# A change to a kernel

A Trainium2 kernel in Tile. Each change is traced through the code before it is run; then its result is given, and at the end why.

## The inputs

From the reference program:

~~~python
D_MODEL = 1024
BATCH = 1
SEQ = 512
DEPTH = 1
DEC_BATCH = 1
DEC_SEQ = 32
PAST_LEN = 1024
CHUNK = 64
D_HEAD = 64
H_A = 6
H_B = 6
H_M = 4
D_A = H_A * D_HEAD
D_B = H_B * D_HEAD
D_M = H_M * D_HEAD
D_MIX = D_A + D_B + D_M
A_LEFT_CHUNKS = 8
A_WINDOW = A_LEFT_CHUNKS * CHUNK
REL_CLIP = 256
H_IDX = 8
D_IDX = 32
TOPK_MAX = 256
N_MEM = 256
Q_BLOCK = 128
ROPE_THETA = 10000.0
EPS = 1e-6
ATTN_SCALE = D_HEAD ** -0.5
COL_SIZES = (D_A, D_A, D_A, D_A, D_B, D_B, D_B, D_B, D_M, D_M, H_IDX * D_IDX, D_IDX, H_IDX)
IN_COLS = sum(COL_SIZES)
kernel_name = 'hymba_chunk_band_dsa_memory_step'
_drawn_inputs = setup_inputs
def setup_inputs(seed: int = 0) -> dict:
    key = jax.random.key(seed)
    ks = jax.random.split(key, 18)
    nrm = lambda k, shape, scale=1.0: jax.random.normal(k, shape, jnp.float32) * scale
    a_rows = min(A_WINDOW, PAST_LEN)
    return {
        'x_prompt': nrm(ks[0], (BATCH, SEQ, D_MODEL)),
        'x_sample': nrm(ks[1], (DEC_BATCH, DEC_SEQ, D_MODEL)),
        'mem_prompt': nrm(ks[2], (BATCH, N_MEM, D_MODEL)),
        'cache_a_k': nrm(ks[3], (DEPTH, DEC_BATCH, a_rows, H_A, D_HEAD)),
        'cache_a_v': nrm(ks[4], (DEPTH, DEC_BATCH, a_rows, H_A, D_HEAD)),
        'cache_b_k': nrm(ks[5], (DEPTH, DEC_BATCH, PAST_LEN, H_B, D_HEAD)),
        'cache_b_v': nrm(ks[6], (DEPTH, DEC_BATCH, PAST_LEN, H_B, D_HEAD)),
        'cache_b_kidx': nrm(ks[7], (DEPTH, DEC_BATCH, PAST_LEN, D_IDX)),
        'cache_mem_k': nrm(ks[8], (DEPTH, DEC_BATCH, N_MEM, H_M, D_HEAD)),
        'cache_mem_v': nrm(ks[9], (DEPTH, DEC_BATCH, N_MEM, H_M, D_HEAD)),
        'norm_mix_g': 1.0 + nrm(ks[10], (DEPTH, D_MODEL), 0.02),
        'w_in': nrm(ks[11], (DEPTH, D_MODEL, IN_COLS), D_MODEL ** -0.5),
        'rel_bias_a': nrm(ks[12], (DEPTH, H_A, 2 * REL_CLIP + 1), 0.1),
        'norm_mem_g': 1.0 + nrm(ks[13], (DEPTH, D_MODEL), 0.02),
        'w_mem_kv': nrm(ks[14], (DEPTH, D_MODEL, 2 * D_M), D_MODEL ** -0.5),
        'w_out': nrm(ks[15], (DEPTH, D_MIX, D_MODEL), D_MIX ** -0.5),
        'norm_final_g': 1.0 + nrm(ks[16], (D_MODEL,), 0.02),
    }
def setup_inputs(seed=0):
    import zlib
    import numpy as np
    out = dict(_drawn_inputs(seed))
    spreads = {}
    factors = {'cache_a_k': 2.917,
     'norm_mix_g': 2.881,
     'rel_bias_a': 8.0,
     'norm_mem_g': 2.729,
     'norm_final_g': 2.857}
    for name, (base, spread) in spreads.items():
        noise = np.random.default_rng([zlib.crc32(name.encode()), seed]).standard_normal(out[name].shape)
        drawn = base * np.exp(spread * noise) if base else spread * noise
        out[name] = __import__('jax').numpy.asarray(drawn.astype(out[name].dtype))
    for name, factor in factors.items():
        out[name] = (out[name] * factor).astype(out[name].dtype)
    return out
~~~

## The kernel

This version passes the check below. Parts that the changes do not touch are left out, as marked.

~~~python
import heapq
from collections import deque
from contextlib import ExitStack
import concourse.bass as bass
import concourse.tile as tile
from concourse import mybir
from concourse.masks import make_identity
from concourse._compat import with_exitstack
F32 = mybir.dt.float32
F32R = mybir.dt.float32r
BF16 = mybir.dt.bfloat16
AF = mybir.ActivationFunctionType
# ... lines 13 to 15 left out
P = 128
# ... lines 17 to 19 left out
D = 1024
# ... lines 21 to 23 left out
NT = S // P
# ... lines 25 to 40 left out
class Op:
# ... lines 42 to 44 left out
        self.after = {}
    def enter(self, last):
        last.update(self.after)
# ... lines 48 to 65 left out
class Line:
    def __init__(self):
# ... lines 68 to 71 left out
        self.last = self.base.copy()
# ... lines 73 to 82 left out
    def cost(self, eng, op, outs, ins, kw):
# ... lines 84 to 104 left out
        if eng == "DVE":
            if op == "tensor_scalar" and chip and outs[0].dtype == F32 and "accum_out" not in kw:
                return 0.13 + n / 1920.0
            return (0.13 if op == "scalar_tensor_tensor" and chip else 0.07) + n / 960.0
        if eng == "ACT":
            t = 0.05 + 0.045 * bool(chip) + n / 1200.0 + (0.19 if "accum_out" in kw else 0)
# ... lines 111 to 117 left out
        if n == 1:
            return 0.57 if kw.get("op") == ALU.pow else 0.22
# ... lines 120 to 183 left out
    def op(self, eng, op, outs, ins, kw):
# ... lines 185 to 203 left out
        new = Op(eng, d, share, [(o, w) for o, w in deps.items()])
        for x in outs_:
            n, b = x.tensor.name, self.box(x)
            self.writes[n] = [e for e in self.writes[n]
                              if not all(q[0] <= p[0] and p[1] <= q[1] for p, q in zip(e[0], b))] + [(b, new)]
            self.reads[n] = {k: o for k, o in self.reads[n].items()
                             if not all(q[0] <= p[0] and p[1] <= q[1] for p, q in zip(k[0], b))}
        for x in ins_:
            self.reads[x.tensor.name][self.box(x), eng] = new
        for x in outs_ + ins_:
            self.users[x.tensor.name][eng] = new
# ... lines 215 to 218 left out
        self.queue[eng].append(new)
        if share and self.queue["POOL" if eng == "DVE" else "DVE"]:
            self.last = self.base.copy()
            self.events()
        else:
            self.begin(new, self.start(new))
    def start(self, o):
        t = self.last[o.eng]
        for j, written in o.deps:
            t = max(t, j.end + (self.lag(j.eng, o.eng) if written else 0.0 if j.eng == o.eng else self.lag(None, o.eng)))
        if o.share:
            t = max(t, self.last["DVE port" if o.eng == "POOL" else "POOL port"])
        return t
    def begin(self, o, t):
        last = self.last
        o.start = t
        if o.eng == "SP":
            o.end = max(t + 1.3, last["DMA"]) + o.d
            o.after = {"SP": t + 0.45, "DMA": o.end}
        else:
            d = o.d
            if o.eng == "PE":
                (self.window, self.busy, self.over, self.slow) = last["array"]
# ... lines 242 to 248 left out
        o.enter(last)
# ... lines 250 to 252 left out
        at = dict.fromkeys(self.queue, 0)
# ... lines 254 to 272 left out
    def at(self, *tiles):
        return When(lambda: max(self.had(x) for x in tiles), self.margin)
# ... lines 275 to 305 left out
    def run(self, quanta):
        for need in quanta:
            self.beside(lambda: max(self.had(x, "PE") for x in need))
    def wait(self, cond):
        while not cond():
            yield self.soon()
class Timed:
    def __init__(self, line, name, engine):
        self.line, self.name, self.engine = line, name, engine
    def __getattr__(self, op):
        fn = getattr(self.engine, op)
        def call(*args, **kw):
            out = kw["out"] if "out" in kw else args[0]
            outs = [out] + ([kw["accum_out"]] if "accum_out" in kw else [])
            if op == "activation":
                kw = dict(kw, func=args[2])
            ins = list(args if "out" in kw else args[1:]) + [x for n, x in kw.items() if n not in ("out", "accum_out")]
# ... lines 323 to 331 left out
        self.line, self.pool = line, pool
# ... lines 333 to 346 left out
def hybrid_step(ctx: ExitStack, tc: tile.TileContext, a: dict):
    ctx.enter_context(tc.manual_schedule())
    nc = tc.nc
    line = Line()
    V, G, A, PE, DMA = (Timed(line, n, e) for n, e in (("DVE", nc.vector), ("POOL", nc.gpsimd), ("ACT", nc.scalar),
                                                       ("PE", nc.tensor), ("SP", nc.sync)))
    def pool(stack, name, side):
        return Slots(line, stack.enter_context(tc.tile_pool(name=name, bufs=1, side=side, reuse_waits="tile")))
# ... lines 355 to 400 left out
    nhalf = cp.tile([P, 1], F32, name="nhalf")
# ... lines 402 to 422 left out
    def rounded(out, in_, scale=1.0):
        A.activation(out, in_, AF.Copy, scale=scale)
# ... lines 425 to 428 left out
    def scaled(out, in_, r):
        n = out.free_size()
        if line.clk["DVE"] + n / 960.0 <= line.clk["ACT"] + n / 1200.0:
            V.tensor_scalar(out, in_, r, None, op0=ALU.mult)
        else:
            A.activation(out, in_, AF.Copy, scale=r)
# ... lines 435 to 453 left out
    NATURAL = {"i": (QI, 296), "ka": (KA, 384), "va": (VA, 384), "kb": (KB, 384), "qb": (QB, 384), "vb": (VB, 384)}
    TURNED = {"qa": QA, "ga": GA, "qm": QM, "gm": GM, "gb": GB}
    for nm in ("i",) + EARLY + LATE:
        if nm in NATURAL:
            c0, n = NATURAL[nm]
            parties.append((nm, len(w_list), n))
            w_cols(w_in, c0, c0 + n)
        elif nm in ("mk", "mv"):
            c0 = 256 * (nm == "mv")
            w_cols(w_mem, c0, c0 + 256)
        else:
            c0 = TURNED[nm[:2]] + int(nm[2]) * P
            w_cols(w_in, c0, c0 + P, 4)
    n_in = len(w_list)
    for ks in (AM, B):
        for c0 in range(0, D, 512):
            for k in ks:
                w_cols(w_out, c0, c0 + 512, 1, k, k + 1)
# ... lines 472 to 500 left out
    def w_split():
        at = {}
        for i in range(len(w_list)):
# ... lines 504 to 539 left out
            tsub(V if i in WV else G, wl, raw, f(wh))
# ... lines 541 to 560 left out
    def sample_rows(nm, n, p):
# ... lines 562 to 567 left out
        if nm[0] == "v":
            G.memset(full[T:2 * T], 0.0)
            G.memset(full[2 * T:P], 0.0)
        A.copy(out, p[0:T, 0:n])
        for q in range(1, 4):
            yield max(line.at(out) - 0.2, line.idle(V) if nm[1:] == "b" else 0)
            V.tensor_tensor(out, p[q * T:(q + 1) * T, 0:n], out, op=ALU.add)
# ... lines 575 to 579 left out
        V.tensor_scalar(out, out, rs[0:T, NT:NT + 1], None, op0=ALU.mult)
# ... lines 581 to 585 left out
    def tokens(acc, xh, xl, w, c, t, c0, c1, first, last):
        wh, wl = w
        o = acc[:, c0:c1]
        for kk in range(2):
# ... lines 590 to 592 left out
            PE.matmul(o, h, wh[:, kk, c0:c1], start=first and kk == 0, stop=False)
            PE.matmul(o, l, wh[:, kk, c0:c1], start=False, stop=False)
            PE.matmul(o, h, wl[:, kk, c0:c1], start=False, stop=last and kk == 1)
# ... lines 596 to 617 left out
    def group_t(done, then=None):
# ... lines 619 to 622 left out
        for c in range(2):
            wh, wl = w_next()
            for kk in range(4):
                k = 4 * c + kk
                yield (wh, wl, xTh[c][:, kk, :], xTl[c][:, kk, :]) + (tuple(acc) if k == 0 else ())
                for w, x, first, last in ((wh, xTh, k == 0, False), (wh, xTl, False, False), (wl, xTh, False, k == NK - 1)):
                    for j in range(2):
                        PE.matmul(acc[j][:, 0:H], w[:, kk, :], x[c][:, kk, j * H:(j + 1) * H], start=first, stop=last)
# ... lines 631 to 670 left out
    def part(h, l, raw, g):
        A.activation(h, raw, AF.Copy, scale=g)
        yield line.at(h) - 0.2
        V.scalar_tensor_tensor(l, raw, g, f(h), op0=ALU.mult, op1=ALU.subtract)
    def x_split():
        for c in range(NK // 2):
# ... lines 677 to 684 left out
            G.tensor_tensor(xF[:, k, :], t[:, :, S:N], gT[0][:, k].unsqueeze(2).broadcast_to([P, 2, T]), op=ALU.mult)
# ... lines 686 to 693 left out
    def rows_load():
# ... lines 695 to 698 left out
        if i < 2:
            t = rp.tile([P, D], F32, tag="nat", name="nat", bufs=2)
        else:
            if i > NT + 1:
                yield from line.wait(lambda: all(i in met for i in range(4)))
            t = cp.tile([P, D], F32, tag=("ka", "va", "ysS", "rank", "gate0")[i - 2], name="nat")
        DMA.dma_start(t[:n], src[r0:r0 + n, :])
        rows_in.append(t)
    def norms():
        for i in range(NT + 1 + NM // P):
# ... lines 709 to 712 left out
            junk = (rp if i <= NT else cp).tile([P, D], BF16, tag="junk" if i <= NT else "q0", name="junk")
            A.activation(junk[:n], t[:n], AF.Square, scale=D ** -0.5, accum_out=ss[:n, i:i + 1])
            yield line.at(ss[:n, i:i + 1]) - 0.2
            V.tensor_scalar(ss[:n, i:i + 1], ss[:n, i:i + 1], EPS, None, op0=ALU.add)
            G.tensor_tensor(rs[:n, i:i + 1], ss[:n, i:i + 1], nhalf[:n], op=ALU.pow)
            normed.add(i)
# ... lines 719 to 734 left out
    line.until(lambda g=x_load(): next(g, 1) == 1)
    make_identity(nc, ident)
    G.memset(nhalf, -0.5)
    A.activation(m8[:, 0:1], nhalf, AF.Copy)
# ... lines 739 to 742 left out
        fill, line.warm = line.warm, None
# ... lines 744 to 746 left out
        line.warm = fill
    line.warm = warm
# ... lines 749 to 766 left out
    G.memset(mb0, 0.0)
    G.memset(mb0[0:64, 64:128], BIG)
# ... lines 769 to 774 left out
    def load_tables(d):
# ... lines 776 to 778 left out
        def scale():
            yield from line.wait(lambda: count["scored"] > 1)
            for t in range(NT):
                yield from line.wait(lambda: t in normed)
                for nm in (f"cos{d}", f"sin{d}"):
                    x = ctab[nm][:, t, :]
                    yield line.at(x, rs[:, t:t + 1])
                    G.tensor_scalar(x, x, rs[:, t:t + 1], None, op0=ALU.mult)
                over[d, t] = True
        if d == 64:
            line.spawn(scale())
    def rope(out, src, rows, nh, d, cos, sin, eng=None):
# ... lines 791 to 796 left out
        V.tensor_tensor(o2, v2, sv, op=ALU.mult)
        V.tensor_tensor(out, src.rearrange("p (h d) -> p h d", d=d), cos.unsqueeze(1).broadcast_to([rows, nh, d]),
                        op=ALU.mult)
        (eng or least(out, V, G)).tensor_tensor(out, t1[:rows, 0:n].rearrange("p (h d) -> p h d", d=d), out, op=ALU.add)
    def rope_s(x, rows, nh, d, cos, sin):
# ... lines 802 to 808 left out
        V.tensor_tensor(t1.rearrange("p (h s d) -> p h s d", s=2, d=h2), v2, sv, op=ALU.mult)
        yield line.idle(V)
        xv = x.rearrange("p (h d) -> p h d", d=d)
        V.tensor_tensor(xv, xv, cos.unsqueeze(1).broadcast_to([rows, nh, d]), op=ALU.mult)
        yield line.idle(V)
        V.tensor_tensor(x, t1, x, op=ALU.add)
        give(p)
    ident4 = rp.tile([P, T], F32, name="ident4")
    for r in range(0, P, T):
        G.tensor_copy(ident4[r:r + T], ident[r:r + T, r:r + T])
# ... lines 819 to 821 left out
    def i_done(t, acc):
# ... lines 823 to 825 left out
        if t > 0:
            A.activation(wI[:, t, :], acc[:, 288:296], AF.Copy, scale=1.0 / 16)
# ... lines 828 to 831 left out
        G.tensor_scalar(key, key, rs[:, t:t + 1], None, op0=ALU.mult)
        if t > 0:
            r = rs[:, t:t + 1]
            G.tensor_scalar(wI[:, t, :], wI[:, t, :], r, r, op0=ALU.mult, op1=ALU.mult)
        indexed.append(t)
    gw = rp.tile([P, NK, 32], F32, name="gw")
    def key_weights():
        for c in range(NK // 2):
# ... lines 840 to 842 left out
            G.tensor_tensor(gw[:, k, :], raws[c][:, :, 256:288], gT[0][:, k].unsqueeze(2).broadcast_to([P, 2, 32]),
                            op=ALU.mult)
# ... lines 845 to 885 left out
    line.run(index_group())
    line.warm = None
# ... lines 888 to 903 left out
        rows = dst.shape[0]
# ... lines 905 to 918 left out
    def picks():
        for t in range(1, NT):
# ... lines 921 to 926 left out
            V.tensor_scalar(y, y, 0.9 * TAKEN, BIG, op0=ALU.is_gt, op1=ALU.mult)
        over["picks"] = True
    def index_prompt():
# ... lines 930 to 942 left out
        for t in range(1, NT):
# ... lines 944 to 958 left out
            for h in range(8):
# ... lines 960 to 965 left out
                if h == 0:
                    V.tensor_scalar(y, r[:, 0:n], wI[:, t, 0:1], None, op0=ALU.mult)
                else:
                    V.scalar_tensor_tensor(y, r[:, 0:n], wI[:, t, h:h + 1], y, op0=ALU.mult, op1=ALU.add)
# ... lines 970 to 972 left out
    def index_sample():
# ... lines 974 to 984 left out
        for h in range(8):
            V.tensor_scalar(wsel[T * (h % 4):T * (h % 4 + 1), h // 4, :, :],
                            ident[0:T, 0:T].unsqueeze(1).broadcast_to([T, 4, T]), wS[:, h:h + 1], None, op0=ALU.mult)
# ... lines 988 to 1046 left out
    def sample_choice():
# ... lines 1048 to 1050 left out
        G.iota(dig, pattern=[[0, 1]], base=0, channel_multiplier=1)
        V.tensor_scalar(dig, dig, 5, None, op0=ALU.logical_shift_right)
        V.memset(dig[0:T], 1)
        G.memset(over4, 0.0)
        for r in range(T, P, T):
            G.tensor_copy(over4[r:r + T], ident[r:r + T, r:r + T].unsqueeze(1).broadcast_to([T, 4, T]))
        V.memset(bf["min"], float(NKS - 2 * TOPK_S) + 0.5)
        def passed(of, bias, least_):
            yield line.at(bias)
            A.activation(junkS, of, AF.Sign, bias=bias, accum_out=s_)
# ... lines 1061 to 1070 left out
        V.tensor_scalar(neg, dig, 30, None, op0=ALU.logical_shift_left)
        flips(neg)
        V.tensor_scalar(neg, neg, flp, None, op0=ALU.bitwise_xor)
        for b in range(30, -1, -2):
            p = yield from passed(ysS, f(neg), bf["min"])
            V.tensor_scalar(ok, p[:, 0:1], 0.5, 1.5, op0=ALU.mult, op1=ALU.add)
            give(p)
            new = thr[b // 2 % 2]
            if b == 30:
                V.tensor_scalar(nxt, ok, 30, None, op0=ALU.logical_shift_left)
                flips(nxt)
                V.tensor_scalar(new, nxt, flp, None, op0=ALU.bitwise_xor)
            else:
                V.tensor_scalar(new, ok, b, old, op0=ALU.logical_shift_left, op1=ALU.bitwise_xor)
            old = new
            if b:
                V.tensor_scalar(neg, dig, b - 2, old, op0=ALU.logical_shift_left, op1=ALU.bitwise_xor)
# ... lines 1088 to 1091 left out
        V.tensor_scalar(t, f(old), -1.0, None, op0=ALU.mult)
        V.scalar_tensor_tensor(m, t, -1.0, t, op0=ALU.mult, op1=ALU.max)
        V.scalar_tensor_tensor(t, m, 1.1754944e-38, t, op0=ALU.is_ge, op1=ALU.mult)
        yield line.idle(V)
        V.tensor_scalar(junkS, ysS, t, None, op0=ALU.is_gt, op1=ALU.add, accum_out=c)
        for i in range(2):
            yield line.idle(V)
            ys = ysS[:, i * HS:(i + 1) * HS]
            V.tensor_scalar(work, ys, t, 3e38, op0=ALU.is_le, op1=ALU.mult)
            yield line.idle(V)
            V.tensor_tensor_reduce(work, in0=work, in1=ys, scale=1.0, scalar=3e38, op0=ALU.add, op1=ALU.min,
                                   accum_out=(m, tr_)[i])
        V.tensor_tensor(m, m, tr_, op=ALU.min)
        V.tensor_scalar(c, c, float(TOPK_S), 1.0, op0=ALU.is_ge, op1=ALU.subtract)
        V.scalar_tensor_tensor(m, c, 3.4e38, m, op0=ALU.mult, op1=ALU.add)
        V.tensor_tensor(t, t, m, op=ALU.max)
        yield line.idle(V)
        V.tensor_scalar(junkS, ysS, t, None, op0=ALU.is_gt, op1=ALU.add, accum_out=c)
        V.tensor_scalar(need, c, -1.0, TOPK_S + 0.5, op0=ALU.mult, op1=ALU.add)
        V.tensor_scalar(junkS, ysS, t, None, op0=ALU.is_equal)
        yield line.idle(V)
        V.tensor_tensor_scan(rank, junkS, junkS, 0.0, op0=ALU.add, op1=ALU.max)
        yield line.idle(V)
        V.scalar_tensor_tensor(rank, rank, need, junkS, op0=ALU.is_lt, op1=ALU.mult)
        yield line.idle(V)
        V.tensor_scalar(ysS, ysS, t, BIG, op0=ALU.is_le, op1=ALU.mult)
        yield line.idle(V)
        V.scalar_tensor_tensor(ysS, rank, 0.5, ysS, op0=ALU.is_lt, op1=ALU.mult)
# ... lines 1120 to 1135 left out
    def gate(nm):
        m, i = "abm".index(nm[1]), int(nm[2])
        def rest(g):
# ... lines 1139 to 1142 left out
            A.activation(t, g, AF.Tanh, scale=0.5)
            yield line.at(t) - 0.2
            if least(g, V, G) is V:
                V.scalar_tensor_tensor(g, t, 1.0, g, op0=ALU.add, op1=ALU.mult)
            else:
                G.tensor_tensor(t, t, g, op=ALU.mult)
                G.tensor_tensor(g, t, g, op=ALU.add)
# ... lines 1150 to 1152 left out
            if left[m, i] == 0:
                gated.add((m, i))
            if left[m] == 0:
                gated.add(m)
        def done(sl, p):
            g = gates[m][:, i, sl]
            V.tensor_tensor(g, p, rb[:, sl], op=ALU.mult)
# ... lines 1160 to 1162 left out
    def queries(nm):
        qT, i = queried["abm".index(nm[1])], int(nm[2])
        def done(sl, p):
            V.scalar_tensor_tensor(qT[:, i, sl], p, -0.125, rb[:, sl], op0=ALU.mult, op1=ALU.mult)
# ... lines 1167 to 1175 left out
    def projections(order):
        nonlocal ka, va
        for nm in order:
# ... lines 1179 to 1187 left out
            if nm[0] == "g":
                line.run(gate(nm))
            elif nm[0] == "q" and nm != "qb":
                line.until(lambda: "rb" in over)
                line.run(queries(nm))
            elif nm[0] == "m":
                line.run(memory(nm, mk if nm == "mk" else mv, f"new_mem_{nm[1]}_p"))
            else:
# ... lines 1196 to 1200 left out
                line.run(project(nm, natural[nm], None if nm == "qb" else of + "_p", of + "_s"))
    def sample(mix, nh, nb, kt, cv, qT, kn, vn, pts, zin):
# ... lines 1203 to 1219 left out
        for g0 in range(0, nh, 4):
# ... lines 1221 to 1226 left out
            if mix == 0:
                V.tensor_scalar(z[0:rows], z[0:rows], -1.0, None, op0=ALU.mult)
# ... lines 1229 to 1240 left out
            for sc, (k0, n) in zip(scs, cuts):
                if mix != 2:
                    V.tensor_tensor_reduce(z[0:rows, k0:k0 + n], in0=sc[0:rows, 0:n], in1=z[0:rows, k0:k0 + n],
                                           scale=1.0, scalar=3e38, op0=ALU.add,
                                           op1=ALU.min, accum_out=st[0:rows, np_:np_ + 1])
# ... lines 1246 to 1253 left out
            A.activation(z[0:rows, 0:nk], src[0:rows, 0:nk], AF.Exp, scale=-1.0, bias=st[0:rows, 4:5],
                         accum_out=st[0:rows, 5:6])
# ... lines 1256 to 1259 left out
            V.tensor_scalar(z[0:rows, 0:nk], z[0:rows, 0:nk], st[0:rows, 6:7], None, op0=ALU.mult)
            yield line.sure(z)
            blocks = []
            for k0 in range(0, nk, 512):
# ... lines 1264 to 1274 left out
                else:
                    G.memset(pt[T:2 * T, 0:rows], 0.0)
                    G.memset(pt[2 * T:P, 0:rows], 0.0)
# ... lines 1278 to 1306 left out
            for e, r in enumerate(HEADS):
                V.scalar_tensor_tensor(ov[r, m0:m1, :], p[r, n * e:n * (e + 1)].rearrange("p (m c) -> p m c", c=T), 0.5,
                                       gates[mix][r, m0:m1, S:N], op0=ALU.mult, op1=ALU.mult)
# ... lines 1310 to 1321 left out
    def out_sample():
        yield from line.wait(lambda: count["done"] >= n_am and 2 in over)
        yield cp.free("q2")
        x = cp.tile([T, D], F32, tag="q2", name="xrS")
        xrS.append(x)
        DMA.dma_start(x, a["x_sample"])
        for need, at_, rows in (((0, 2), 0, (0,)), ((0, 2), 4, (512,)), ((1, 2), 8, (0, 512))):
# ... lines 1329 to 1342 left out
    def out_rows(xrS, ps, rows):
        for p, c0 in zip(ps, rows):
            x = xrS[:, c0:c0 + 512]
            for q in range(4):
                yield max(line.at(p, x) - 0.2, line.idle(V))
                V.tensor_tensor(x, p[q * T:(q + 1) * T, :], x, op=ALU.add)
            give(p)
        if len(rows) > 1:
            yield from line.wait(lambda: ready)
            for c0 in rows:
                yield from settle(NT, c0, 512)
# ... lines 1354 to 1389 left out
    def parts(name, src, w, scale, sub):
        h = ap.tile([P, S], F32R, tag=name, name=name)
        l = ap.tile([P, S], F32R, tag=name + "l", name=name + "l")
        rounded(h[:, 0:w], src, scale)
        yield line.at(h) - 0.3
        if scale == 1.0:
            tsub(sub, l[:, 0:w], src, f(h)[:, 0:w])
        else:
            sub.scalar_tensor_tensor(l[:, 0:w], src, scale, f(h)[:, 0:w], op0=ALU.mult, op1=ALU.subtract)
# ... lines 1399 to 1401 left out
    def split_q(src, scale, sub):
        return parts("q", src, S, scale, sub)
# ... lines 1404 to 1432 left out
    class Pair:
# ... lines 1434 to 1436 left out
        def finish(self, o_ps, sl):
# ... lines 1438 to 1441 left out
            V.scalar_tensor_tensor(o[:, 0:n], o_ps[:, 0:n], 0.5, gates[self.m][:, self.hp, sl], op0=ALU.mult,
                                   op1=ALU.mult)
# ... lines 1444 to 1447 left out
            tsub(G, l[:, self.hp, sl], o[:, 0:n], f(h)[:, self.hp, sl])
    class Masked:
# ... lines 1450 to 1474 left out
        def exp(self, src, i):
            t, r, c, n = self.parts[i]
            for e in range(2):
                x = src[r][e][:, c:c + n]
                yield line.at(x, self.of(0, i, e)) - LAG
                A.activation(self.z[r][e][:, c:c + n], x, AF.Exp, scale=-1.0, bias=self.of(0, i, e),
                             accum_out=self.of(1, i, e))
        def score(self, sc):
            for i, (t, r, c, n) in enumerate(self.parts):
                for e in range(2):
                    x = sc[r][e][:, c:c + n]
                    yield line.at(x) - LAG
                    V.tensor_tensor_reduce(self.z[r][e][:, c:c + n], in0=x, in1=self.sub(e, t, n), scale=1.0, scalar=3e38,
                                           op0=ALU.add, op1=ALU.min, accum_out=self.of(0, i, e))
# ... lines 1489 to 1568 left out
    def biases():
        for h in range(6):
# ... lines 1571 to 1575 left out
            if h % 2:
                yield line.at(t)
                V.tensor_scalar(t, t, -1.0, None, op0=ALU.mult)
                yield line.at(t) - 0.2
                G.memset(t[0:64, :, S - 64:S], BIG)
# ... lines 1581 to 1585 left out
    for hp in range(3):
        pair = Pair(0, hp, lambda hp=hp: both(split_q(queried[0][:, hp, 0:S], 1.0, G), keys_of(ka, hp)), lambda: va)
        pair.needs = lambda hp=hp: 2 * hp + 1 in nbs and f"qa{hp}" in over
        units += [Masked(pair, ts, lambda e, t, n, hp=hp: nbs[2 * hp + e][:, S - n:S]) for ts in TILES]
    for hp in range(2):
        pair = Pair(2, hp, lambda hp=hp: both(split_q(queried[2][:, hp, 0:S], 1.0, G), keys_of(mk, hp)), lambda: mv)
# ... lines 1592 to 1601 left out
    projections(EARLY)
    projections(LATE)
    line.until(lambda: 1 in gated and all(n in over and n in news for n in ("kb", "qb", "vb")))
    rox.close()
    xpx.close()
    ob = pool(ctx, "ob", "left")
    wq.append(pool(ctx, "wq", "left"))
    xr = [ob.tile([P, D], F32, name=f"xr{t}") for t in range(NT - 1)]
    for t in range(NT - 1):
        DMA.dma_start(xr[t], a["x_prompt"][t * P:(t + 1) * P, :])
    def last_rows():
        yield from line.wait(lambda: xrS)
        xr.extend([cp.tile([P, D], F32, tag="gate2", name="xr3"), xrS[0]])
        DMA.dma_start(xr[NT - 1], a["x_prompt"][(NT - 1) * P:S, :])
    line.spawn(last_rows())
    def sample_b():
        sp = pool(p2, "sp", "right")
        kt = [sp.tile([P, NKS], F32, name="keysB")]
        pts = [cp.tile([P, S], F32, tag=tag, name="ptS") for tag in ("mk", "mv")]
        kt += [ob.tile([P, NKS + (i - 1) * P], F32, name=f"keysB{i}") for i in range(1, 3)]
        for m, t in enumerate(kt):
            DMA.dma_start(t[:, 0:PAST], a["cache_b_k"][m * P:(m + 1) * P, :])
        cbv = []
        def values():
            yield from line.wait(lambda: used["done"] >= n_in + 4)
            cbv.extend((yield from load_cache(("gate0", "q0"), 4, a["cache_b_v"])))
        line.spawn(values())
        yield from line.wait(lambda: "choice" in over and all(n in news for n in ("kb", "qb", "vb")))
        z2 = cp.tile([P, NKS], F32, tag="rank", name="z2")
        V.tensor_copy(z2[0:2 * T], ysS[0:2 * T])
        yield from room()
        qbS = sp.tile([P, 3, T], F32, name="qbS")
        p = bank()
        for hp in range(3):
            PE.transpose(p[:, hp * T:(hp + 1) * T], news["qb"][:, hp * P:(hp + 1) * P], ident[:T, :T])
        rounded(qbS, p[:, 0:3 * T].rearrange("p (m c) -> p m c", m=3), -0.125)
        give(p)
        yield from sample(1, 6, 8, [t[:, 0:NKS] for t in kt], cbv, qbS, news["kb"], news["vb"],
                          pts + [kt[2][:, NKS:]],
                          lambda g0, rows: z2 if g0 else ysS)
    line.spawn(sample_b())
    def out_part(ks, c0, done, order, apart=()):
        ws = []
        for t in order:
            halves = 2 if t in apart else 1
            n = 512 // halves
            for f0 in range(0, 512, n):
                line.until(lambda: len(xr) > t)
                acc, = take(1)
                o = acc[:, 0:n]
                for i, k in enumerate(ks):
                    if i == len(ws):
                        ws.append(w_next(1 + i))
                    wh, wl = (w[:, 0, f0:f0 + n] for w in ws[i])
                    st, en = i == 0, i == len(ks) - 1
                    m, kk = (0, k) if k < 3 else (1, k - 3) if k < 6 else (2, k - 6)
                    unit = next(u for u in units if (u.pair.m, u.pair.hp) == (m, kk) and u.sl.start <= t * P < u.sl.stop)
                    line.until(lambda: unit.done)
                    h, l = (x[:, kk, t * P:(t + 1) * P] for x in oT[m])
                    yield (wh, wl, h, l) + ((acc,) if st else ())
                    PE.matmul(o, h, wh, start=st, stop=False)
                    PE.matmul(o, l, wh, start=False, stop=False)
                    PE.matmul(o, h, wl, start=False, stop=en)
                line.spawn(evict([acc], [1], lambda _, p, t=t, f0=f0, n=n: residual(t, p[:, 0:n], c0 + f0, n),
                                 lambda t=t, f0=f0, n=n: done(t, c0 + f0, n)))
    def residual(t, acc, c0, n):
        x = xr[t][:, c0:c0 + n]
        V.tensor_tensor(x, acc[:, 0:n], x, op=ALU.add)
    for c0 in range(0, D, 512):
        line.run(out_part(AM, c0, lambda *_: None, range(NT)))
    gf = sq = ss = None
    def final():
        nonlocal gf, sq, ss
        yield from line.wait(lambda: 1 in over and count["done"] == len(units))
        p2.close()
        fp = pool(ctx, "fp", "left")
        gf = fp.tile([P, D], F32, name="gf")
        DMA.dma_start(gf, a["norm_final_g"].unsqueeze(0).broadcast_to([P, D]))
        sq = fp.tile([P, 512], F32, name="sq")
        ss = fp.tile([P, NT + 1, 8], F32, name="ss")
# ... lines 1682 to 1687 stand in the diff
        j = pieces[t]
        pieces[t] += 1
# ... lines 1690 to 1719 stand in the diff
                          range(NT), (NT - 1,) if c0 else ()))
    while line.tasks:
        line.task()
_OUTS = [
    ("y_prompt", (S, D), (1, S, D)), ("y_sample", (T, D), (1, T, D)),
    ("new_a_k_p", (S, 384), (1, 1, S, 6, 64)), ("new_a_v_p", (S, 384), (1, 1, S, 6, 64)),
    ("new_b_k_p", (S, 384), (1, 1, S, 6, 64)), ("new_b_v_p", (S, 384), (1, 1, S, 6, 64)),
    ("new_b_kidx_p", (S, 32), (1, 1, S, 32)),
    ("new_mem_k_p", (NM, 256), (1, 1, NM, 4, 64)), ("new_mem_v_p", (NM, 256), (1, 1, NM, 4, 64)),
    ("new_a_k_s", (T, 384), (1, 1, T, 6, 64)), ("new_a_v_s", (T, 384), (1, 1, T, 6, 64)),
    ("new_b_k_s", (T, 384), (1, 1, T, 6, 64)), ("new_b_v_s", (T, 384), (1, 1, T, 6, 64)),
    ("new_b_kidx_s", (T, 32), (1, 1, T, 32)),
]
def _layout(inputs):
    import numpy as np
    two_d = {
        "x_prompt": (S, D), "x_sample": (T, D), "mem_prompt": (NM, D), "cache_a_v": (S, 384), "cache_b_v": (PAST, 384),
        "cache_mem_v": (NM, 256), "w_in": (D, 3880), "w_mem_kv": (D, 512), "w_out": (D, D), "norm_final_g": (D,),
    }
    turned = {
        "cache_a_k": (S, 384), "cache_b_k": (PAST, 384), "cache_b_kidx": (PAST, 32), "cache_mem_k": (NM, 256),
        "norm_mix_g": (NK, P), "norm_mem_g": (NK, P),
    }
    arrays = {n: np.ascontiguousarray(np.asarray(inputs[n]).reshape(s)) for n, s in two_d.items()}
    arrays.update((n, np.ascontiguousarray(np.asarray(inputs[n]).reshape(s).T)) for n, s in turned.items())
    arrays["x_t"] = np.ascontiguousarray(np.concatenate([arrays["x_prompt"], arrays["x_sample"]]).T)
    arrays["mem_t"] = np.ascontiguousarray(arrays["mem_prompt"].T)
    table = np.asarray(inputs["rel_bias_a"])[0]
    d = np.clip((S - P) + np.arange(P)[:, None] - np.arange(S)[None, :], -256, 256) + 256
    arrays["bias_p"] = np.ascontiguousarray(table[:, d].transpose(1, 0, 2))
    d = np.clip(S + np.arange(T)[:, None] - np.arange(N)[None, :], -256, 256) + 256
    arrays["bias_s"] = np.ascontiguousarray(table[:, d].reshape(6 * T, N))
    pos = np.concatenate([np.arange(S), PAST + np.arange(T)]).astype(np.float32)
    for w in (64, 32):
        inv = (10000.0 ** (-np.arange(w // 2) * 2.0 / w)).astype(np.float32)
        ang = pos[:, None] * inv[None, :]
        c, s = np.cos(ang), np.sin(ang)
        arrays[f"cos{w}"] = np.concatenate([c, c], axis=1)
        arrays[f"sin{w}"] = np.concatenate([-s, s], axis=1)
    return arrays
def _build(arrays):
    import concourse.bacc as _bacc
    nc = _bacc.Bacc("TRN2", target_bir_lowering=False, num_devices=1)
    args = {}
    for name, v in arrays.items():
        args[name] = nc.dram_tensor(f"in_{name}_dram", v.shape, mybir.dt.from_np(v.dtype), kind="ExternalInput").ap()
    for i, (name, shape, _) in enumerate(_OUTS):
        args[name] = nc.dram_tensor(f"out_{i}_dram", shape, F32, kind="ExternalOutput").ap()
    with tile.TileContext(nc) as tc:
        hybrid_step(tc, args)
    return nc
def kernel(**inputs):
    from concourse.bass_utils import run_bass_kernel_spmd as _run
    arrays = _layout(inputs)
    nc = _build(arrays)
    r = _run(nc, [{f"in_{k}_dram": v for k, v in arrays.items()}], core_ids=[0])
    return tuple(r.results[0][f"out_{i}_dram"].reshape(full) for i, (_, _, full) in enumerate(_OUTS))
~~~

## The check

Each version is built for the chip and then run in the instruction-level simulator with its race detector on. The run must end, and the outputs must be finite and agree with the reference within bounds. A version can fail by a data race, a semaphore race, a deadlock, NaN or inf, wrong values, a read of memory that it has not written, or a refusal by the build. The simulator fills memory that was never written with NaN and refuses most reads of bytes that still belong to an earlier tile. Tile gives a tile its slot at its first write; tiles of one tag take their slots in the order in which the code first writes them, while other ready work may be reordered; a deadlock over slots is found when the kernel is built.

## Change 1, to the kernel above

~~~diff
--- before.py
+++ after.py
@@ -1682,6 +1682,8 @@
         ready.append(True)
     line.spawn(final())
     pieces = [0] * (NT + 1)
+    summed = [0] * (NT + 1)
+    GAINED = 768
     def settle(t, c0, n):
         rows = P if t < NT else T
         x = xr[t][:, c0:c0 + n]
@@ -1690,30 +1692,35 @@
         yield from line.wait(lambda: ready)
         s_ = ss[:rows, t, :]
         new, run, old = s_[:, 2 * j:2 * j + 1], s_[:, 2 * j + 1:2 * j + 2], s_[:, 2 * j - 1:2 * j]
-        last = t == NT - 1 and c0 + n == D
+        last = c0 + n == D
         yield line.at(x) - 0.2
-        if last:
-            V.tensor_tensor_reduce(sq[:rows, 0:n], in0=x, in1=x, scale=1.0 / D, scalar=0.0, op0=ALU.mult, op1=ALU.add,
-                                   accum_out=new)
+        if last and NT - 2 <= t < NT:
+            yield from line.wait(lambda: summed[t] == j)
+            V.tensor_tensor_reduce(sq[:rows, 0:n], in0=x, in1=x, scale=1.0 / D, scalar=old, op0=ALU.mult, op1=ALU.add,
+                                   accum_out=run)
         else:
             A.activation(sq[:rows, 0:n], x, AF.Square, scale=D ** -0.5, accum_out=new)
-        if j == 0 or t == NT - 2:
-            G.tensor_tensor(x, x, gf[:rows, c0:c0 + n], op=ALU.mult)
-        yield line.at(new) - 0.2
-        if c0 + n < D:
+            yield line.at(new) - 0.2
             if j == 0:
                 V.tensor_scalar(run, new, EPS, None, op0=ALU.add)
             else:
                 G.tensor_tensor(run, new, old, op=ALU.add)
+        summed[t] += 1
+        if last:
+            yield line.at(run) - 0.2
+            G.tensor_tensor(run, run, nhalf[:rows], op=ALU.pow)
+        m = min(n, GAINED - c0)
+        if m > 0:
+            G.tensor_tensor(x[:, 0:m], x[:, 0:m], gf[:rows, c0:c0 + m], op=ALU.mult)
+        if not last:
             return
-        G.tensor_tensor(run, new, old, op=ALU.add)
-        G.tensor_tensor(run, run, nhalf[:rows], op=ALU.pow)
         yield line.at(run) - 0.2
         y = xr[t]
-        m = D if t == NT - 2 else 512
+        m = GAINED - P if t == NT - 1 else GAINED
         A.activation(y[:rows, 0:m], y[:rows, 0:m], AF.Copy, scale=run)
-        if m < D:
-            V.scalar_tensor_tensor(y[:rows, m:D], y[:rows, m:D], run, gf[:rows, m:D], op0=ALU.mult, op1=ALU.mult)
+        if m < GAINED:
+            V.tensor_scalar(y[:rows, m:GAINED], y[:rows, m:GAINED], run, None, op0=ALU.mult)
+        V.scalar_tensor_tensor(y[:rows, GAINED:D], y[:rows, GAINED:D], run, gf[:rows, GAINED:D], op0=ALU.mult, op1=ALU.mult)
         DMA.dma_start(a["y_prompt"][t * P:(t + 1) * P, :] if t < NT else a["y_sample"], y)
     for c0 in range(0, D, 512):
         line.run(out_part(B, c0, lambda t, c, n: line.spawn(settle(t, c, n)),
~~~

### Trace

1. The diff, in order.
- Hunk 1 adds the Python list `summed` (five counters) and `GAINED = 768`. No buffer.
- Hunk 2a: `last` becomes `c0 + n == D` for every `t`.
- Hunk 2b: for `t` = 2 and 3, the last piece runs `V.tensor_tensor_reduce` with `scalar=old`, `accum_out=run`, after a trace-time wait on `summed[t] == j`. It touches `xr[t]`, `sq`, `ss`.
- Hunk 2c: the running-sum step moves under `else`; `G pow` on `run` moves ahead of the gain.
- Hunk 2d: the gain multiply covers `x[:, 0:m]`, `m = min(n, 768 - c0)`.
- Hunk 2e: the final scaling is cut at 768 (640 and 768 for `t` = 3), with a new `V.tensor_scalar`.
- No pool tag, PSUM bank or tile shape changes.

2. Constants. `y_prompt` is `(S, D)` with SEQ = 512, so NT = 4; T = 32. The call passes `(NT - 1,) if c0 else ()` as `apart`. The pieces `(c0, n)` are:
- `t` = 0, 1, 2: (0, 512), (512, 512), j = 0, 1.
- `t` = 3: (0, 512), (512, 256), (768, 256), j = 0, 1, 2.
- `t` = 4, from `out_rows`: (0, 512), (512, 512), through `yield from`, one after the other.

3. Indices in `ss` `[P, 5, 8]`. j = 0: `new` = 0, `run` = 1, `old` is the empty slice `-1:0`, formed but unused. j = 1: `new` = 2, `run` = 3, `old` = 1. j = 2: `new` = 4, `run` = 5, `old` = 3. All are below 8. `last` never holds at j = 0, so the empty `old` never reaches the reduce.

4. Does the sum still hold EPS once and every column once?
- `t` = 0, 1, 4: j = 0 writes column 0 by the Square accumulator, then `V.tensor_scalar(run, new, EPS, ...)` writes column 1. j = 1 writes column 2, then `G.tensor_tensor(run, new, old, op=ALU.add)` gives column 3, then `pow`. This is the earlier arithmetic.
- `t` = 2: j = 1 reduces x·x/1024 over columns 512 to 1023 with seed column 1, into column 3.
- `t` = 3: column 1 = s0 + EPS, column 3 = column 2 + column 1, column 5 = column 3 + sum over 768 to 1023.
The printed uses of `tensor_tensor_reduce` pair `scalar=0.0` with `op1=ALU.add` and `scalar=3e38` with `op1=ALU.min`, the identity of each reduction, so `scalar` is the seed. Each total is mean(x²) + EPS, positive, and `pow` with −0.5 is finite.

5. Is `scalar=old` a legal operand? It is a `[128, 1]` fp32 SBUF slice starting at partition 0. The Trainium skill, page "DVE: scalar operands, raw-bit mode, write accounting and state across instructions", states that a `[P, 1]` operand can be read per partition at its own dtype. `x`, `x` and `old` all start in quadrant 0, so the start-partition comparison among SBUF inputs holds. Whether the builder of this one instruction takes a pointer as its seed is not printed, and the Trainium skill does not say; this stays the open risk of the change.

6. Is `old` written in trace order before the reduce reads it? Tile draws dependencies from the order of tracing. `summed[t] += 1` follows the write of `run` with no `yield` between. For `t` = 2, j = 1 passes `summed[2] == 1` only after column 1 is traced. For `t` = 3, j = 2 needs `summed[3] == 2`, so both j = 0 and j = 1 have traced their writes, column 3 included. The read then carries a read-after-write edge to the Vector reduce, from the Pool add for `t` = 3 and from `V.tensor_scalar` for `t` = 2, and Tile places that semaphore.

7. Can the trace-time wait stall? `summed[3]` goes 0, 1, 2 through j = 0 and j = 1, neither of which waits on `summed`; only j = 2 makes it 3, after its own wait. The equality cannot be skipped. Those tasks need only `ready`, as before. The same count gives 0, 1 for `t` = 2, so the wait ends.

8. The pieces without that wait: `t` = 0, 1 at j = 1 and `t` = 3 at j = 1 read `old` after `yield line.at(x) - 0.2` and `yield line.at(new) - 0.2`. Piece j = 0 writes column 1 after the same two yields, and its Square is likely queued on ScalarE first, since it was spawned in the first `out_part` pass; both pieces first wait on `ready`, and no counter fixes their order there. Its `new` is then due earlier in the timing model, and its add is likely traced earlier. These yields are those of the version before. For `t` = 4 the pieces run in sequence, which fixes the order outright.

9. Does the gain reach every column exactly once?
- (0, 512): m = min(512, 768) = 512, columns 0 to 511.
- (512, 512): m = 256, columns 512 to 767; `x[:, 0:256]` pairs with `gf[:rows, 512:768]`.
- (512, 256): m = 256, columns 512 to 767.
- (768, 256): m = 0, skipped.
The closing `scalar_tensor_tensor` applies `gf[:rows, 768:1024]`. Coverage is 0 to 1023 with no overlap for every `t`. For `t` = 4, `x` has 32 partitions and `gf[:32, ...]` matches.

10. Does `run` scale every column once? For `t` ≠ 3, ScalarE scales 0 to 767 and VectorE 768 to 1023; `m < GAINED` is false. For `t` = 3, ScalarE takes 0 to 639, `V.tensor_scalar` 640 to 767, `scalar_tensor_tensor` 768 to 1023. The `pow` is traced before the second `yield line.at(run)`, so all three read the inverse root.

11. Is the square taken before the gain overwrites `x`? In each piece the Square or reduce is traced ahead of the Pool multiply on the same columns, a write-after-read across engines that Tile orders. On GpSimd the neighbours in the last piece of `t` = 0, 1 and 4 are add, `pow`, gain: `pow` reads what the add wrote, a read-after-write that Tile orders, and the gain touches other bytes; for `t` = 2 and 3 `pow` reads what the Vector reduce wrote.

12. Can the final scaling or the DMA be traced before an earlier piece's gain? Where a piece already had the Pool gain, it now comes later in that piece. In a piece that is not last, no `yield` stands between the write of `run`, the counter and the gain multiply. So once `old` is in the trace, that piece's gain is too. For `t` = 3, `summed[3] == 2` implies gains on 0 to 511 and 512 to 767 are traced before j = 2 goes on. The DMA of `y` follows all writers.

13. `sq` is now written by VectorE for `t` = 2 as well, columns 0 to 511, inside `[P, 512]`. It is only written, and the write-after-write against ScalarE's Squares is tracked on the tile. The removed `G` add for the last piece carried the dependency on column 3; the reduce's `scalar` input now carries it.

14. Weighing. The sums, gains and scales each cover 1024 columns once, no index leaves its tile, and no allocation grows. The riskiest new access is the read of `old` as the seed of the reduce, closed for ordering by `yield from line.wait(lambda: summed[t] == j)`. A build refusal of the pointer seed is possible but nothing printed shows it. The version is expected to pass.

Verdict before the run: it passes the check (chance of passing: 85 in 100).

### Result

The version passed the check.

## Why change 1 passed

A near version read memory that it had not written, or went out of bounds:

~~~text
RuntimeError: Attempt to read data for sbuf tensor ss_4509 (id: 522) accessed memory that's potentially conflicting with
  - q_4104 (line 336, id: 489)
~~~

From that version to this one:

~~~diff
--- before.py
+++ after.py
@@ -1683,4 +1683,5 @@
     line.spawn(final())
     pieces = [0] * (NT + 1)
+    summed = [0] * (NT + 1)
     GAINED = 768
     def settle(t, c0, n):
@@ -1695,4 +1696,5 @@
         yield line.at(x) - 0.2
         if last and NT - 2 <= t < NT:
+            yield from line.wait(lambda: summed[t] == j)
             V.tensor_tensor_reduce(sq[:rows, 0:n], in0=x, in1=x, scale=1.0 / D, scalar=old, op0=ALU.mult, op1=ALU.add,
                                    accum_out=run)
@@ -1704,4 +1706,5 @@
             else:
                 G.tensor_tensor(run, new, old, op=ALU.add)
+        summed[t] += 1
         if last:
             yield line.at(run) - 0.2
~~~

The weakest place is the new read of `old` as the seed in `V.tensor_tensor_reduce(..., scalar=old, ..., accum_out=run)`. In the near version that branch has, past the wait on `ready`, one pause, `yield line.at(x) - 0.2`, before it reads `old`. The piece before it writes that column only after a second pause, `yield line.at(new) - 0.2`. The pieces are separate spawned tasks, so the last piece can be traced before the earlier one has traced its add.

Two rules decide. Tile draws dependencies in trace order, so a read traced before its write gets no wait; and the simulator refuses most reads of bytes that still belong to an earlier tile. The near version lacks `yield from line.wait(lambda: summed[t] == j)` and `summed[t] += 1`; its message names a read of `ss_4509` in conflict with `q_4104`. `ss` lives in pool `fp`, opened after `p2.close()`, and likely took over bytes of `q`. The message does not name the column: likely column 3 for `t` = 3, whose two last pieces are 256 wide and follow each other; column 1 for `t` = 2 is the other candidate.

The wait holds the reduce until `summed[t]` counts every earlier write of `run`. In the kernel before the change, `old` was read by `G.tensor_tensor(run, new, old, op=ALU.add)` only after `yield line.at(new) - 0.2`.

The trace in hindsight. Step 6 decided it: `summed[t] == j` puts the write of column 1 (`t` = 2) and column 3 (`t` = 3) in the trace before the reduce reads it, the fault the near version shows.

The pass settles the doubt of step 5, the build takes `scalar=old`, and confirms the seed reading inferred in step 4; the chip was not run. Step 2 rested on a call of `out_rows` that is left out and on a T that only the input shapes give. Step 8 rested on the timing model, whose `had` and `margin` lines are left out; the pass confirms that order for this build.

To carry over. Where spawned generator tasks pass a running sum through an SBUF column, and a change removes a pause ahead of the read, check that a counter or wait forces the earlier task's write into the trace first. Without it the read can be traced with no writer and meet the bytes of an earlier tile.
